# A change to a kernel

A Trainium2 kernel in raw Bass. Each change is traced through the code before it is run; then its result is given, and at the end why.

## The inputs

From the reference program:

~~~python
D_MODEL = 1024
BATCH = 1
SEQ = 1024
DEPTH = 1
DEC_BATCH = 1
DEC_SEQ = 32
PAST_LEN = 1024
CHUNK = 64
Q_BLOCK = 128
HEAD_DIM = 64
FOX_HEADS = 8
DSA_HEADS = 8
DSA_KV_HEADS = 2
IDX_HEADS = 4
IDX_DIM = 64
IDX_TOPK_MAX = 256
ROPE_THETA = 500000.0
ROT_DIM = HEAD_DIM // 4
FOX_WIDTH = FOX_HEADS * HEAD_DIM
DSA_WIDTH = DSA_HEADS * HEAD_DIM
DSA_KV_WIDTH = DSA_KV_HEADS * HEAD_DIM
MIX_WIDTH = FOX_WIDTH + DSA_WIDTH
D_FF = -(-8 * D_MODEL // (3 * 256)) * 256
ALPHA = (2 * DEPTH) ** 0.25
BETA = (8 * DEPTH) ** -0.25
LN_EPS = 1e-5
FORGET_BIAS_INIT = 3.0
IN_SIZES = (FOX_WIDTH, FOX_WIDTH, FOX_WIDTH, FOX_HEADS,
            DSA_WIDTH, DSA_KV_WIDTH, DSA_KV_WIDTH, IDX_HEADS * IDX_DIM, IDX_DIM, IDX_HEADS)
IN_WIDTH = sum(IN_SIZES)
IN_VALUE_PARTS = (2, 6)
kernel_name = "fox_dsa_hybrid_stream_step"
_drawn_inputs = setup_inputs
def setup_inputs(seed: int = 0) -> dict:
    key = jax.random.key(seed)
    ks = jax.random.split(key, 20)
    f32 = jnp.float32
    n = lambda k, s: jax.random.normal(k, s, f32)
    x_prompt = n(ks[0], (BATCH, SEQ, D_MODEL))
    x_sample = n(ks[1], (DEC_BATCH, DEC_SEQ, D_MODEL))
    cache_fox_k = n(ks[2], (DEPTH, DEC_BATCH, PAST_LEN, FOX_HEADS, HEAD_DIM))
    cache_fox_v = n(ks[3], (DEPTH, DEC_BATCH, PAST_LEN, FOX_HEADS, HEAD_DIM)) * BETA
    cache_fox_logf = jax.nn.log_sigmoid(FORGET_BIAS_INIT + n(ks[4], (DEPTH, DEC_BATCH, PAST_LEN, FOX_HEADS)))
    cache_dsa_k = n(ks[5], (DEPTH, DEC_BATCH, PAST_LEN, DSA_KV_HEADS, HEAD_DIM))
    cache_dsa_v = n(ks[6], (DEPTH, DEC_BATCH, PAST_LEN, DSA_KV_HEADS, HEAD_DIM)) * BETA
    cache_idx_k = n(ks[7], (DEPTH, DEC_BATCH, PAST_LEN, IDX_DIM))
    col_scale = jnp.concatenate([jnp.full((sz,), BETA if i in IN_VALUE_PARTS else 1.0, f32)
                                 for i, sz in enumerate(IN_SIZES)])
    w_in = n(ks[8], (DEPTH, D_MODEL, IN_WIDTH)) * D_MODEL ** -0.5 * col_scale
    b_forget = FORGET_BIAS_INIT + 0.5 * n(ks[9], (DEPTH, FOX_HEADS))
    w_out = n(ks[10], (DEPTH, MIX_WIDTH, D_MODEL)) * MIX_WIDTH ** -0.5 * BETA
    ln1_g = 1.0 + 0.05 * n(ks[11], (DEPTH, D_MODEL))
    ln1_b = 0.02 * n(ks[12], (DEPTH, D_MODEL))
    w_gate = n(ks[13], (DEPTH, D_MODEL, D_FF)) * D_MODEL ** -0.5
    w_up = n(ks[14], (DEPTH, D_MODEL, D_FF)) * D_MODEL ** -0.5 * BETA
    w_down = n(ks[15], (DEPTH, D_FF, D_MODEL)) * D_FF ** -0.5 * BETA
    ln2_g = 1.0 + 0.05 * n(ks[16], (DEPTH, D_MODEL))
    ln2_b = 0.02 * n(ks[17], (DEPTH, D_MODEL))
    return {"x_prompt": x_prompt, "x_sample": x_sample,
            "cache_fox_k": cache_fox_k, "cache_fox_v": cache_fox_v, "cache_fox_logf": cache_fox_logf,
            "cache_dsa_k": cache_dsa_k, "cache_dsa_v": cache_dsa_v, "cache_idx_k": cache_idx_k,
            "w_in": w_in, "b_forget": b_forget, "w_out": w_out, "ln1_g": ln1_g, "ln1_b": ln1_b,
            "w_gate": w_gate, "w_up": w_up, "w_down": w_down, "ln2_g": ln2_g, "ln2_b": ln2_b}
def setup_inputs(seed=0):
    import zlib
    import numpy as np
    out = dict(_drawn_inputs(seed))
    spreads = {}
    factors = {'cache_fox_k': 2.694,
     'cache_fox_logf': 8.0,
     'cache_dsa_k': 3.407,
     'cache_idx_k': 3.069,
     'ln1_b': 2.841,
     'ln2_b': 2.88}
    for name, (base, spread) in spreads.items():
        noise = np.random.default_rng([zlib.crc32(name.encode()), seed]).standard_normal(out[name].shape)
        drawn = base * np.exp(spread * noise) if base else spread * noise
        out[name] = __import__('jax').numpy.asarray(drawn.astype(out[name].dtype))
    for name, factor in factors.items():
        out[name] = (out[name] * factor).astype(out[name].dtype)
    return out
~~~

## The kernel

This version passes the check below. Parts that the changes do not touch are left out, as marked.

~~~python
import concourse.bass as bass
from concourse import mybir
F32 = mybir.dt.float32
F32R = mybir.dt.float32r
BF16 = mybir.dt.bfloat16
FP16 = mybir.dt.float16
I32 = mybir.dt.int32
I8 = mybir.dt.int8
I16 = mybir.dt.int16
U16 = mybir.dt.uint16
ALU = mybir.AluOpType
ACT = mybir.ActivationFunctionType
P = 128
D = 1024
KD = D // P
SEQ, NEW, PAST = 1024, 32, 1024
ROWS = SEQ + NEW
NT = SEQ // P
TILES = [(t, t * P, P) for t in range(NT)] + [(NT, SEQ, NEW)]
KEYS_S = PAST + NEW
HD = 64
FOX_H, DSA_H, KV_H, IDX_H = 8, 8, 2, 4
# ... lines 23 to 26 left out
D_FF = -(-8 * D // (3 * 256)) * 256
# ... lines 28 to 43 left out
SEG = []
# ... lines 45 to 50 left out
NSEG = len(SEG)
# ... lines 52 to 62 left out
        self.nc, self.at, self.end = nc, start, end
# ... lines 64 to 130 left out
    return sum(n for _, n in GROUPS[g][1])
UNITS = []
for _g, (_name, _, _tr) in enumerate(GROUPS):
# ... lines 134 to 147 left out
    for part in (lower, upper):
# ... lines 149 to 154 left out
def project(nc, d, c):
    from contextlib import ExitStack
    with ExitStack() as ctx:
        def sem(name):
            return ctx.enter_context(nc.semaphore(name))
# ... lines 160 to 175 left out
        half = tr + (rest - tr) // 2
# ... lines 177 to 180 left out
        relu = [a(f"relu{s}", [P, KEYS_S], F32) for s in range(2)]
        past_ik = a("past_ik", [P, PAST], F32)
        b = Places(nc, half, rest)
        iT_hi = b("iT_hi", [P, 3, ROWS], F32R)
        iT_lo = b("iT_lo", [P, 3, ROWS], F32R)
        iT_new = b("iT_new", [P, 3, NEW], F32)
# ... lines 187 to 192 left out
        iwff = pl("iwff", [P, NT + 1, IDX_H + FOX_H], F32)
# ... lines 194 to 209 left out
        sides = pl("sides", [P, NSEG], F32)
        most = pl("most", [P, NSEG], F32)
        konst = pl("konst", [P, NSEG], F32)
        top_value = pl("top_value", [P, NSEG], F32)
        top_key = pl("top_key", [P, NSEG], F32)
        bias_new = pl("bias_new", [FOX_H, NEW], F32)
        score, ident = c["score"], c["ident"]
        pj = ctx.enter_context(nc.psum_tensor("pj", [P, 2, 512], F32))
        pi = ctx.enter_context(nc.psum_tensor("pi", [P, 6 * 512], F32))
        allowed, lowered, offset = (pi[:, c0:c0 + NSEG] for c0 in (1024, 1032, 1040))
# ... lines 220 to 229 left out
        i_qk, i_relu, i_sum = sem("i_qk"), sem("i_relu"), sem("i_sum")
# ... lines 231 to 244 left out
        def hi_plane(j):
            _, at, rows, L = SEG[j]
            return score[0:rows, at:at + L].bitcast(I16)[:, 0:L]
        def lo_plane(j):
            _, at, rows, L = SEG[j]
            return score[0:rows, at:at + L].bitcast(U16)[:, L:2 * L]
        def key(j):
            _, at, rows, L = SEG[j]
            return score[0:rows, at:at + L]
        def above(j):
            buf = key_buf[:, :].bitcast(F32) if MASKED.index(j) % 2 else above_buf[:, :]
            return buf[0:SEG[j][2], 0:SEG[j][3]]
        def side(j):
            _, at, rows, L = SEG[j]
            return score[0:rows, at:at + L].bitcast(BF16)[:, 0:L]
        def flags(i, j):
            at = i * KEYS_S
            return key_buf[0:SEG[j][2], :].bitcast(BF16)[:, at:at + SEG[j][3]]
        def ranks(j):
            if j % 2 and j > 1 or j == NSEG - 1:
                return w_raw[0:SEG[j][2], :, :].rearrange("p k n -> p (k n)")[:, 0:SEG[j][3]]
            at = 512 if j == 1 else 0
            return pi[0:SEG[j][2], at:at + SEG[j][3]]
        def junk(j):
            rows, L = SEG[j][2:]
            if j == NSEG - 1:
                return key_buf[0:rows, :].bitcast(I8)[:, 3072:3072 + L]
            return pi[0:rows, 0:L]
        def marks(i, j):
            at = i * 896
            return key_buf[0:SEG[j][2], :].bitcast(BF16)[:, at:at + SEG[j][3]]
# ... lines 276 to 279 left out
        def bank(u, rows, n):
            b = bank_number(u)
            at = 512 * ((b + 1) % 6)
            return pj[0:rows, b, 0:n] if b < 2 else pi[0:rows, at:at + n]
# ... lines 284 to 287 left out
        def stage_value(i):
            return sum({"dkv": 32, "fq": 0}.get(GROUPS[UNITS[STAGED[j]][0]][0], 16)
# ... lines 290 to 294 left out
        MASKED = ON_ACT[0] + ON_ACT[1] + ON_DVE[0] + ON_DVE[1]
        def ready_in_slot(u):
# ... lines 297 to 303 stand in the diff
        FILLERS = range(last + 1, last + 1 + len(IDX) // PARTS)
        AFTER = range(FILLERS[-1] + 1, len(UNITS))
        @block.sync
        def _(sp):
# ... lines 308 to 329 left out
            for r in range(2):
                sp.dma_start(past_ik[r * HD:(r + 1) * HD, :], d["past_ikT"]).then_inc(past_loaded, 16)
            n_out = 0
            for g in range(NG):
# ... lines 334 to 336 left out
                for u in OF_GROUP[g]:
                    _, t, ch = UNITS[u]
                    if GROUPS[g][2]:
# ... lines 340 to 345 left out
                        continue
# ... lines 347 to 354 left out
                    if u not in STAGED:
                        continue
# ... lines 357 to 381 left out
            sp.dma_start(d["bias_s"][:, PAST:KEYS_S], bias_new[:, :]).then_inc(bias_stored, 16)
# ... lines 383 to 389 left out
        def _(act):
# ... lines 391 to 397 left out
            def copy_out(u):
# ... lines 399 to 401 left out
                if u in STAGED:
                    i = STAGED.index(u)
                    if i >= NSTAGE:
                        act.wait_ge(stage_free[i % NSTAGE], stage_value(i - NSTAGE))
                        if STAGED[i - NSTAGE] in TRANS:
# ... lines 407 to 413 stand in the diff
                    nc.scalar.activation(stage[i % NSTAGE][:, :], bank(u, P, TC), ACT.Copy, scale=sc)
                    nc.scalar.activation(hi[:, m, ch * TC:(ch + 1) * TC], bank(u, P, TC), ACT.Copy,
# ... lines 416 to 418 left out
                if name == "ix":
                    if t == 0:
                        act.wait_ge(consts, 5)
                    nc.scalar.copy(iwff[0:rows, t, :], bank(u, rows, IX + IDX_H + FOX_H)[:, IX:])
# ... lines 423 to 426 left out
            def index_hi():
                for t, r0, rows in TILES:
                    act.wait_ge(i_tr, t + 1)
                    src = pi[:, (t % 6) * 512:(t % 6) * 512 + 3 * P].rearrange("p (a r) -> p a r", a=3)
                    nc.scalar.copy(iT_hi[:, :, r0:r0 + rows], src[:, :, 0:rows]).then_inc(i_hi, 1)
            def planes(j):
                rows, L = SEG[j][2:]
                act.wait_ge(key_done, j + 1)
                halves = key_buf[0:rows, 0:L]
                nc.scalar.copy(hi_plane(j), halves.bitcast(I16)[:, 1:2 * L:2])
                nc.scalar.copy(lo_plane(j), halves.bitcast(U16)[:, 0:2 * L:2]).then_inc(planes_done, 1)
            def index_relu():
                act.wait_ge(z_done, 1)
# ... lines 440 to 456 stand in the diff
            nc.scalar.copy(most[:, 0:1], want[:, 0:1])
            act.wait_ge(w0_loaded, 16)
# ... lines 459 to 483 left out
            def count(plane, j, bias, into):
# ... lines 485 to 487 left out
                rows, col = SEG[j][2], slice(COL[j], COL[j] + 1)
# ... lines 489 to 491 left out
            act.wait_ge(i_relu, len(IDX))
            act.wait_ge(planes_done, NSEG)
            for p, plane in enumerate((hi_plane, key)):
                for r in range(BITS):
                    for part in range(2):
                        act.wait_ge(aim[part], aims(p, r))
                        for j in ON_ACT[part]:
                            if p == 1 and r == 0:
                                act.wait_ge(rest_done, 6 if j == NSEG - 1 else MASKED.index(j) + 1)
                            count(plane, j, candidate, cnt)
                        evacuate((p * (BITS + 1) + r) * 2 + part)
                if p == 0:
                    act.wait_ge(top_set, 1)
                    for i, j in enumerate(MASKED):
# ... lines 506 to 508 left out
                        nc.scalar.activation(above(j), hi_plane(j), ACT.Identity, scale=65536.0,
                                             bias=top_value[0:SEG[j][2], col]).then_inc(above_done, 1)
# ... lines 511 to 513 left out
            for j in range(NSEG):
                rows = SEG[j][2]
# ... lines 516 to 521 left out
        def _(pool):
# ... lines 523 to 533 left out
            nc.gpsimd.memset(iwff[:, :, :], 0.0).then_inc(consts, 1)
# ... lines 535 to 543 left out
            def rope(view, t, rows, heads):
# ... lines 545 to 547 left out
                for out, x, y in ((ra, x1, co), (rb, x2, si), (rc, x2, co), (rd, x1, si)):
                    nc.gpsimd.tensor_tensor(out[0:rows, 0:heads, :], x, y, ALU.mult).then_inc(rope_step, 1)
# ... lines 550 to 557 left out
            for g in range(NG):
# ... lines 559 to 561 left out
                for u in OF_GROUP[g]:
                    _, t, ch = UNITS[u]
                    if GROUPS[g][2]:
# ... lines 565 to 570 left out
                        continue
                    if u not in ROPED:
                        continue
                    rows = TILES[t][2]
                    pool.wait_ge(unit_out, u + 1)
                    if name == "ix":
                        view, heads = ix_row[0:rows, t, 0:IX].rearrange("p (h e) -> p h e", e=HD), IDX_H + 1
# ... lines 578 to 595 left out
        def _(pe):
            def unit(u, ks=range(KD)):
# ... lines 598 to 600 left out
                if ks[0] == 0:
                    if u and u == OF_GROUP[g][0]:
                        pe.wait_ge(w_lo_done, g + 1)
                    if before_in_bank(u) is not None:
                        pe.wait_ge(unit_out, before_in_bank(u) + 1)
                    if bank_number(u) >= 2 and u >= AFTER[0]:
                        pe.wait_ge(i_relu, len(IDX))
                for k in ks:
# ... lines 609 to 622 left out
                if ks[-1] == KD - 1:
                    mm.then_inc(unit_done, 1)
            def index_transposes():
                pe.wait_ge(consts, 5)
                for t, r0, rows in TILES:
# ... lines 628 to 631 left out
                    for a_ in range(3):
                        mm = nc.tensor.transpose(pi[:, o + a_ * P:o + a_ * P + rows],
                                                 ix_row[0:rows, t, a_ * P:(a_ + 1) * P], ident[0:rows, 0:rows])
                    mm.then_inc(i_tr, 1)
            def index_scores():
# ... lines 637 to 662 stand in the diff
            for first in (0, TOGETHER):
                for k in range(KD):
                    for u in range(first, first + TOGETHER):
# ... lines 666 to 675 left out
            for t, r0, rows in TILES:
                mm = nc.tensor.transpose(pi[0:FOX_H, r0:r0 + rows], c["logf"][0:rows, t, :], ident[0:rows, 0:rows])
# ... lines 678 to 682 left out
        def _(dve):
            def key_of(j):
                t, at, rows, L = SEG[j]
                bits, k = score[0:rows, at:at + L].bitcast(I32), key_buf[0:rows, 0:L]
# ... lines 687 to 713 left out
            did(nc.vector.tensor_tensor(zf[:, :, :], iwff[:, :, IDX_H:IDX_H + FOX_H],
                                        bf[:, :].unsqueeze(1).broadcast_to((P, NT + 1, FOX_H)), ALU.add))
            settled()
            nc.vector.scalar_tensor_tensor(az[:, :, :], zf[:, :, :], -1.0, zf[:, :, :], ALU.mult, ALU.max)\
                .then_inc(z_done, 1)
            for t, r0, rows in TILES:
                dve.wait_ge(i_hi, t + 1)
                src = pi[:, (t % 6) * 512:(t % 6) * 512 + 3 * P].rearrange("p (a r) -> p a r", a=3)
                nc.vector.tensor_tensor(iT_lo[:, :, r0:r0 + rows], src[:, :, 0:rows],
                                        f32(iT_hi[:, :, r0:r0 + rows]), ALU.subtract).then_inc(i_lo, 1)
            dve.wait_ge(i_lo, NT + 1)
            nc.vector.tensor_tensor(iT_new[:, :, :], f32(iT_hi[:, :, SEQ:ROWS]), f32(iT_lo[:, :, SEQ:ROWS]),
                                    ALU.add).then_inc(i_new, 1)
# ... lines 727 to 744 stand in the diff
                    key_of(j)
            def one(j, x):
                return x[0:SEG[j][2], COL[j]:COL[j] + 1]
# ... lines 748 to 765 left out
            def move(p, r, part):
                cols, b = SETS[part], 2.0 ** (BITS - 1 - r)
                dve.wait_ge(step, n[0])
                nc.vector.scalar_tensor_tensor(candidate[:, cols], reached[:, cols], b, lowered[:, cols], ALU.mult,
# ... lines 770 to 805 left out
            for j in range(NSEG):
                did(nc.vector.memset(konst[:, j:j + 1], TOPK - SEG[j][3] / 2))
# ... lines 808 to 811 left out
            for j in range(NSEG):
                on_act = j in ON_ACT[0] + ON_ACT[1]
                did(nc.vector.memset(allowed[:, COL[j]:COL[j] + 1], float(SEG[j][3] - (2 if on_act else 1) * TOPK)))
            aim_first(-2.0 ** 15)
            settled()
            dve.wait_ge(planes_done, NSEG)
            search(0, hi_plane)
            settled()
            nc.vector.tensor_scalar(top_value[:, :], top_key[:, :], -65536.0, None, ALU.mult).then_inc(top_set, 1)
# ... lines 821 to 824 left out
            dve.wait_ge(rest_done, NSEG)
# ... lines 826 to 829 left out
            for j0 in range(0, NSEG, 2):
                pair = range(j0, min(NSEG, j0 + 2))
# ... lines 832 to 835 left out
                for s in range(5):
                    for i, j in enumerate(pair):
                        rows, L = SEG[j][2:]
# ... lines 839 to 844 left out
                        dve.wait_ge(step, n[0] - (len(pair) - 1))
# ... lines 846 to 856 left out
                        else:
                            nc.vector.tensor_scalar(key(j), e, 0.0, -BIG, ALU.is_le, ALU.mult).then_inc(ranked, 1)
# ... lines 859 to 871 left out
    def __init__(self, tile, head, keys, sample=False):
        self.tile, self.head, self.keys, self.sample = tile, head, keys, sample
# ... lines 874 to 877 left out
        self.keys = max(it.keys for it in items)
# ... lines 879 to 888 left out
        self.batch, self.part, self.at = batch, part, at
# ... lines 890 to 901 left out
        for batch, part in parts:
# ... lines 903 to 929 left out
    before = list(reversed(batches[0].items))
# ... lines 931 to 935 left out
        it.after = [o for o in items[:n] if o.sample or it.sample or o.small == it.small][-1:]
# ... lines 937 to 967 left out
        after = batches[batch.b + 2]
# ... lines 969 to 983 left out
    for _ in range(count):
        nc.tensor.matmul(out, left, right, start=True, stop=True)
def attention(nc, ctx, pl, exps, scales, c, tag, batches, parts_of_steps, ahead, source, loads, pe_first, act_first, dve_first, logits, bias,
              sample_values, sample_cols, places, out_sample, sp_beside=None, act_beside=None, pool_beside=None,
              dve_beside=None, pe_between=None, act_between=None, dve_between=None, spread=False, idle=(0, 0, 0)):
    def sem(name):
        return ctx.enter_context(nc.semaphore(f"{tag}_{name}"))
    ident = c["ident"]
    steps, slots, before, items = plan(batches, parts_of_steps, ahead)
# ... lines 993 to 1023 left out
        at = 1024 if it.small else 0
# ... lines 1025 to 1054 left out
    def _(pe):
# ... lines 1056 to 1062 left out
        def transposes(x):
# ... lines 1064 to 1073 left out
            else:
                for y in x.pieces:
                    keys = slice(y.part * P, (y.part + 1) * P)
# ... lines 1077 to 1177 left out
    def _(pool):
        scaled = [0]
        def values(g):
            i = groups.index(g)
            if scaled[0]:
                pool.wait_ge(normed, scaled[0])
            if i >= 2:
                pool.wait_ge(pv_done, batches[closes[groups[i - 2]]].last.k + 1)
            v = source(pool, g)
            nc.gpsimd.tensor_copy(v_parts[g % 2][:, :, 0:HD], v).then_inc(v_hi_done, 1)
            pool.wait_ge(v_hi_done, i + 1)
            nc.gpsimd.tensor_tensor(v_parts[g % 2][:, :, HD:2 * HD], v, f32(v_parts[g % 2][:, :, 0:HD]),
                                    ALU.subtract).then_inc(v_lo_done, 1)
        for batch in batches:
# ... lines 1192 to 1202 left out
            for out, _, scale in places(batch):
                if scaled[0]:
                    pool.wait_ge(normed, scaled[0])
                nc.gpsimd.tensor_tensor(out, out, scale(scales), ALU.mult).then_inc(normed, 1)
# ... lines 1207 to 1267 left out
def fox(nc, d, c):
    from contextlib import ExitStack
    with ExitStack() as ctx:
        def sem(name):
            return ctx.enter_context(nc.semaphore(name))
# ... lines 1273 to 1279 left out
        k1 = Places(nc, c["rest"] + 2 * KD * ROWS * 4 + 4 * KD * 256, c["end"])
# ... lines 1281 to 1349 left out
        def loads(sp, b):
# ... lines 1351 to 1363 left out
            elif b == 1:
                stack_head(sp, 3)
                sp.wait_ge(c_done, 4)
                sp.dma_start(d["bias_s"][:, 0:PAST], bias_s[:, :]).then_inc(bias_stored, 16)
# ... lines 1368 to 1392 left out
        def pe_between(pe, i):
            in_wait({1: 13, 3: 7}.get(i, 0))
        def dve_first(dve):
# ... lines 1396 to 1408 left out
            nc.vector.tensor_tensor_scan(bias_s[:, 0:PAST - 1][:, ::-1], lf_past[:, 1:PAST][:, ::-1],
                                         lf_past[:, 1:PAST][:, ::-1], 0.0, ALU.add, ALU.bypass).then_inc(c_done, 1)
# ... lines 1411 to 1417 left out
        def logits(pe, it, out):
            if not it.sample:
                pe.wait_ge(*((stacked_odd, 48 * (it.head // 2 + 1)) if it.head % 2 else (stacked_even, 96 * (it.head // 2 + 1))))
                q, k_hi, k_lo = stacked(it.head)
                qs = slice(it.tile * P, (it.tile + 1) * P)
                for k0 in range(0, it.keys, 512):
                    ks = slice(k0, min(it.keys, k0 + 512))
# ... lines 1425 to 1460 left out
MIX_ORDER = [1, 5, 2, 6, 3, 7, 0, 4, NT]
# ... lines 1462 to 1476 left out
        _, r0, rows = TILES[t]
        sp.dma_start(c["q_row"][0:rows, t, :], d["dq"][r0:r0 + rows, :]).then_inc(c["loaded"][t], 16)
def dsa(nc, d, c):
    from contextlib import ExitStack
    with ExitStack() as ctx:
        def sem(name):
            return ctx.enter_context(nc.semaphore(name))
# ... lines 1484 to 1502 left out
        mT, mix_s, ident, score, corner = c["mT"], c["mix_s"], c["ident"], c["score"], c["corner"]
        half = NT // 2
# ... lines 1505 to 1514 left out
        def loads(sp, b):
# ... lines 1516 to 1528 left out
            for j in range(4):
                sp.dma_start(mask_s[j * NEW:(j + 1) * NEW, :], score[0:NEW, at:at + KEYS_S]).then_inc(late_loaded, 16)
# ... lines 1531 to 1657 left out
        def logits(pe, it, out):
            g = it.head // 4
            if not it.sample:
                qs = slice(it.tile * P, (it.tile + 1) * P)
                for k0 in range(0, it.keys, 512):
                    ks = slice(k0, min(it.keys, k0 + 512))
# ... lines 1664 to 1669 left out
            for k0 in list(range(0, PAST, 512)) + [PAST]:
                k1 = min(k0 + 512, KEYS_S)
# ... lines 1672 to 1704 left out
        _, first_row, _ = TILES[MIX_ORDER[0]]
        first_cols = slice(first_row, first_row + P)
        both = max(b.b for b in batches if not b.sample and b.items[0].tile == MIX_ORDER[0])
# ... lines 1708 to 1714 left out
        def act_beside(act, slot):
# ... lines 1716 to 1722 left out
            if n == M_FIRST:
                act.wait_ge(S["sems"]["pv_done"], batches[NT - 1].last.k + 1)
                act.wait_ge(S["sems"]["normed"], 2 * (both + 1))
# ... lines 1726 to 1742 left out
class Norm:
# ... lines 1744 to 1766 left out
    def half(self, t, h):
# ... lines 1768 to 1798 left out
def mix_out(nc, d, c, sem, pp, t_rows):
# ... lines 1800 to 1820 left out
    py = pp[:, 4:8, :].rearrange("p b n -> p (b n)")
# ... lines 1822 to 1872 left out
        for half in range(2):
# ... lines 1874 to 1920 left out
    def vector(dve, beside):
        for n, p in enumerate(order_of_places):
            rows, t = TILES[MIX_ORDER[p]][2], MIX_ORDER[p]
            if p == NT:
# ... lines 1925 to 1927 left out
                nc.vector.scalar_tensor_tensor(y, y, ALPHA, ys[0:NEW, :], ALU.mult, ALU.add).then_inc(pre_done, 1)
# ... lines 1929 to 1931 left out
            else:
# ... lines 1933 to 1939 left out
                nc.vector.scalar_tensor_tensor(y, x_row[p % 2][:, :], ALPHA, py[:, 1024 * (p % 2):1024 * (p % 2) + D],
                                               ALU.mult, ALU.add).then_inc(pre_done, 1)
# ... lines 1942 to 1945 left out
NB = D_FF // (2 * P)
# ... lines 1947 to 1954 left out
S_OUT = 2 * NB + 3
# ... lines 1956 to 1963 left out
W_AT = {"T1": 0, "T3": 1, "T4": 2, "T2": 3}
OPENS = [True, False, True, True, False, False, True]
# ... lines 1966 to 1973 stand in the diff
    return s + 1 - sum(1 for p in range(2, 7) if p * NB + NB - 1 < s)
def added_at(p, i, k):
# ... lines 1976 to 1998 left out
def copied(name, j, part=None):
# ... lines 2000 to 2012 left out
def mix_and_ffn(nc, d, c):
    from contextlib import ExitStack
    with ExitStack() as ctx:
        def sem(name):
            return ctx.enter_context(nc.semaphore(name))
# ... lines 2018 to 2049 left out
        for name, at in (("T1", [gated_at + j * 2 * D for j in range(4)]),
                         ("T2", [c["x_row0_at"], c["x_row0_at"] + 2 * D, c["ln1_gain_at"], c["ln1_gain_at"] + 2 * D])):
# ... lines 2052 to 2068 left out
        at = Places(nc, gated_at, spare_at)
# ... lines 2070 to 2085 left out
        (t_loaded, t_stored, s_stored), (t_loaded_at, t_stored_at, s_stored_at) = c["loaded"][6:9], c["loaded_at"][6:9]
# ... lines 2087 to 2096 left out
        NM = 2 * NB
        NP = NM * NQ
# ... lines 2099 to 2107 left out
        def s_block(name):
            half = int(name[2]) - 1
            x = pp[:, int(name[1]) - 1, 0:KH * NEW].rearrange("p (a r) -> p a r", r=NEW)
            return x[:, :, 16 * half:16 * half + 16].rearrange("p a (c r) -> p a c r", c=2)
# ... lines 2112 to 2116 left out
        def weight(m, name):
# ... lines 2118 to 2126 left out
        def _(sp):
# ... lines 2128 to 2138 left out
            def store_s(b):
                sp.wait_ge(s_summed, 4 * (b + 1))
                sp.dma_start(d["down_a"][A_AT["S1"]:A_AT["S4"] + 1, b].rearrange("i p n -> p i n"),
                             s_parts[b == NB - 1][:, :, :])\
                    .then_inc(s_stored, 16)
            def load_t(n):
# ... lines 2145 to 2158 stand in the diff
                    .then_inc(t_stored, 16)
            def load_step(s):
                p, b = s // NB, s % NB
                left, right, _ = DOWN[p]
                if s >= RAWS:
                    sp.wait_ge(lo_done, s - RAWS + 1)
                else:
                    sp.wait_ge(*[(w_lo_done, NP - NQ), (product_done, NP - NQ + 3), (w_lo_done, NP), (product_done, NP - NQ + 6)][s])
                if left[0] == "S":
                    sp.wait_ge(s_stored, s_stored_at + 16 * (b + 1))
                else:
                    sp.wait_ge(a_stored, 48 * (b + 1))
                raw, loaded = raws[s % RAWS], raw_loaded[s % RAWS]
                sp.dma_start(raw[:, 0:4 * P], d["down_a"][A_AT[left], b]).then_inc(loaded, 16)
                if wide(s):
                    f = 2 * b + p
                    sp.dma_start(raw[:, 4 * P:12 * P], d["w_down"][f * P:(f + 1) * P, :]).then_inc(loaded, 16)
                elif right == "B22":
                    f = 2 * b + 1
                    sp.dma_start(raw[:, 4 * P:8 * P], d["w_down"][f * P:(f + 1) * P, 512:D]).then_inc(loaded, 16)
                else:
                    sp.wait_ge(t_stored, t_stored_at + 32 * (b + 1))
                    sp.dma_start(raw[:, 4 * P:8 * P], d["down_w"][W_AT[right], b]).then_inc(loaded, 16)
# ... lines 2182 to 2190 left out
            for m in range(NM):
                if m % 2 == 0 and m:
                    store_a(m // 2 - 1)
# ... lines 2194 to 2211 stand in the diff
            load_step(7)
            for s in range(8, STEPS):
                load_step(s)
# ... lines 2215 to 2222 left out
            for i, t in enumerate(LN_ROUND[1]):
                for half in range(2):
                    sp.wait_ge(shifted_done, 2 * i + half + 1)
                    cols = slice(512 * half, 512 * half + 512)
# ... lines 2227 to 2229 left out
        def _(pe):
# ... lines 2231 to 2259 left out
            def products(n, q, chunks=(0, 1), ks=range(KH)):
                _, name, to = SCHEME[q]
                opens = q in (0, 1, 3, 5)
                for k in ks:
                    wh, wl = w_hi[n % 2][:, k, :], w_lo[n % 2][:, k, :]
                    for i, (l, x) in enumerate([(wh, hi), (wh, lo), (wl, hi)]):
                        for ch in chunks:
# ... lines 2267 to 2301 left out
            products(3, 2, ks=range(KH // 2, KH)).then_inc(product_done, 1)
# ... lines 2303 to 2310 left out
            products(4, 4, ks=range(KH // 2, KH)).then_inc(product_done, 1)
# ... lines 2312 to 2344 left out
            def before_tile(p, i):
                if p == 0:
                    pe.wait_ge(*((c11_done, NB) if i < 2 else (u3_done, NM)))
                elif p == 1:
                    pe.wait_ge(added, added_at(0, i, 2))
                elif p == 2:
                    pe.wait_ge(*((c12_done, NM) if i < 2 else (sample_out, 3)))
# ... lines 2352 to 2368 left out
            def sample_product(s):
# ... lines 2370 to 2372 left out
                if s == 0:
                    pe.wait_ge(c21_done, NM)
# ... lines 2375 to 2400 left out
        def _(act):
            def split(n):
# ... lines 2403 to 2414 left out
                nc.scalar.copy(w_hi[n % 2][:, :, :], weight(m, name)).then_inc(w_hi_done, 1)
# ... lines 2416 to 2496 left out
            def split_step(s):
# ... lines 2498 to 2503 left out
                elif before % NB == NB - 1 and not wide(before):
                    act.wait_ge(tile_done, 4 * (before // NB + 1))
# ... lines 2506 to 2508 left out
            for s in range(STEPS):
# ... lines 2510 to 2512 left out
                elif s == 3:
                    act.wait_ge(s_kept, NB)
                    act.wait_ge(c12_done, NM)
                    nc.scalar.copy(a_pair[:, :, 0:NEW], a_s[:, :, :]).then_inc(pair_hi, 1)
                elif s == S_OUT:
                    act.wait_ge(use_done, 2 * NB)
                    act.wait_ge(c12_done, NM)
# ... lines 2520 to 2522 left out
        def _(pool):
# ... lines 2524 to 2533 left out
            def times(b, name, i):
                pool.wait_ge({"C22": c22_done, "C21": c21_done, "C12": c12_done}[name], 2 * b + 2)
                pool.wait_ge(silu_done, 4 * b + 4)
                nc.gpsimd.tensor_tensor(of_gated(name), of_gated(name), other[:, :], ALU.mult).then_inc(times_up, 1)
# ... lines 2538 to 2573 left out
            for m in range(1, NM):
# ... lines 2575 to 2585 left out
            last_of(NB - 1)
# ... lines 2587 to 2591 left out
        def _(dve):
            def mix_weights(m, names):
                dve.wait_ge(w_loaded[m % 2], w_at[m % 2] + 16 * (m // 2 + 1))
                for name in names:
# ... lines 2596 to 2601 left out
                    nc.vector.tensor_tensor(mixed[name][:, :, :], weight(m, x), weight(m, z), op).then_inc(w_mixed, 1)
# ... lines 2603 to 2607 left out
            def sum_activations(b):
                dve.wait_ge(times_up, 3 * (b + 1))
                dve.wait_ge(c11_done, b + 1)
                if b == NB - 1:
# ... lines 2612 to 2616 left out
                def part(i):
                    return s_parts[b == NB - 1][:, i - 1, :].rearrange("p (c n) -> p c n", c=2)
                a11, a12, a21, a22 = (prompt(of_gated(x)) for x in ("C11", "C21", "C12", "C22"))
                for i, (out, left, right, op) in enumerate(((part(1), a21, a22, ALU.add), (part(3), a11, a21, ALU.subtract),
                                                            (part(2), part(1), a11, ALU.subtract),
                                                            (part(4), a12, part(2), ALU.subtract))):
                    if i >= 2:
# ... lines 2624 to 2630 stand in the diff
                        dve.wait_ge(t_summed, 4 * n + i)
                    nc.vector.tensor_tensor(out, left, right, ALU.subtract).then_inc(t_summed, 1)
            def lows(name, j):
# ... lines 2634 to 2674 left out
            for m in range(NM):
# ... lines 2676 to 2678 left out
                if up:
                    dve.wait_ge(silu_done, 4 * b + 1)
                    dve.wait_ge(product_done, n + 3)
                    nc.vector.tensor_tensor(two(of_gated("C11")), two(of_gated("C11")), area("X"), ALU.mult)\
# ... lines 2683 to 2688 stand in the diff
                nc.vector.tensor_tensor(two(u3[:, :]), area("Y"), two(p1[:, :]), ALU.add).then_inc(u3_done, 1)
                dve.wait_ge(u3_done, m + 1)
                if not up and b >= 1:
                    dve.wait_ge(a_stored, 48 * b)
                if up and b >= 1:
# ... lines 2694 to 2701 stand in the diff
                if up:
                    dve.wait_ge(times_up, 3 * b + 1)
                nc.vector.tensor_tensor(two(other[:, :] if up else of_gated("C21")), two(u3[:, :]), area("V"), ALU.subtract)\
# ... lines 2705 to 2712 stand in the diff
                if up:
                    dve.wait_ge(times_up, 3 * b + 2)
                nc.vector.tensor_tensor(two(other[:, :] if up else of_gated("C12")), area("Z"), two(u2[:, :]), ALU.add)\
                    .then_inc(c12_done, 1)
            def add(p, i):
                dve.wait_ge(tile_done, 4 * p + i + 1)
                if p == 0:
                    dve.wait_ge(rows_moved, 48)
                for k, (t0, half) in enumerate(ADDED[p]):
                    o, new = y[:, t0 + i, 512 * half:512 * half + 512], pp[:, DOWN[p][2] + i, :]
                    before = added_before(p, (t0, half))
                    if before is None:
                        ins = nc.vector.scalar_tensor_tensor(o, o, ALPHA, new, ALU.mult, ALU.add)
                    else:
                        dve.wait_ge(added, added_at(before, i, ADDED[before].index((t0, half))))
                        ins = nc.vector.tensor_tensor(o, o, new, ALU.subtract if p == 6 else ALU.add)
                    ins.then_inc(added, 1)
            def half_moments(p, i, t0, half):
                dve.wait_ge(added, added_at(p, i, ADDED[p].index((t0, half))))
                norm.half(t0 + i, half)
            def add_samples():
                o = y[0:NEW, NT, :].rearrange("p (h n) -> p h n", h=2)
                dve.wait_ge(use_done, 2 * NB)
                for half in range(2):
                    nc.vector.scalar_tensor_tensor(o[:, half, :], o[:, half, :], ALPHA, pp[0:NEW, 6 + half, :], ALU.mult,
# ... lines 2738 to 2746 left out
            def shift_rows(t, n):
                dve.wait_ge(centred_done, t - 3)
                for half in range(2):
                    cols = slice(512 * half, 512 * half + 512)
                    norm.shifted(dve, t, y[:, t, cols], cols, n).then_inc(shifted_done, 1)
            for s in range(2, STEPS):
# ... lines 2753 to 2757 left out
                elif s == 4:
                    sum_activations(NB - 1)
                elif s == NB + 3:
# ... lines 2761 to 2768 left out
                elif s == 4 * NB + 3:
                    for i in range(4):
                        add(3, i)
                for p, at in ((1, S_SCALE + 1), (2, 3 * NB + 4), (4, 5 * NB + 3)):
                    i = s - at
                    if 0 <= i < 4:
                        add(p, i)
                        if p == 1:
                            half_moments(1, i, 0, 0)
# ... lines 2778 to 2787 stand in the diff
                add(6, i)
                half_moments(6, i, 4, 0)
                norm.gather(dve, t)
                norm.centred(dve, t, y[:, t, :]).then_inc(centred_done, 1)
                shift_rows(t, 5 + i)
_OUTS = {"y": (ROWS, D), "fkT": (FOX_H * HD, ROWS), "fv": (ROWS, FOX_H * HD), "logf": (ROWS, FOX_H),
         "dk": (ROWS, KV_H * HD), "dv": (ROWS, KV_H * HD), "ik": (ROWS, HD)}
_SCRATCH = {"dq": (ROWS, DSA_H * HD), "negc": (FOX_H, SEQ), "bias_s": (FOX_H, KEYS_S)}
def kernel(**inputs):
# ... lines 2797 to 2805 left out
    arrays = {
# ... lines 2807 to 2810 left out
        "past_fkT": i["cache_fox_k"][0, 0].reshape(PAST, -1).T, "past_fv": i["cache_fox_v"][0, 0].reshape(PAST, -1),
        "past_logfT": i["cache_fox_logf"][0, 0].T, "past_dkT": i["cache_dsa_k"][0, 0].reshape(PAST, -1).T,
        "past_dv": i["cache_dsa_v"][0, 0].reshape(PAST, -1), "past_ikT": i["cache_idx_k"][0, 0].T,
# ... lines 2814 to 2832 left out
~~~

## The check

Each version is built for the chip and then run in the instruction-level simulator with its race detector on. The run must end, and the outputs must be finite and agree with the reference within bounds. A version can fail by a data race, a semaphore race, a deadlock, NaN or inf, wrong values, a read of memory that it has not written, or a refusal by the build. The simulator fills memory that was never written with NaN and refuses most reads of bytes that still belong to an earlier tile.

## Change 1, to the kernel above

~~~diff
--- before.py
+++ after.py
@@ -297,7 +297,15 @@
             k = u - AFTER[0]
             rows = sum(not GROUPS[UNITS[v][0]][2] for v in AFTER)
             return (4 * min(k, rows) + 5 * max(0, k - rows) + 4) // 3
-        IDX = [(j, h) for j in range(NSEG) for h in range(IDX_H)]
+        def chunks(j):
+            L = SEG[j][3]
+            if j == NSEG - 1:
+                return [(0, 512), (512, PAST), (PAST, KEYS_S)]
+            n = -(-L // 512)
+            return [(i * L // n, (i + 1) * L // n) for i in range(n)]
+        IDX = [(j, k, pair) for j in range(NSEG) for k in chunks(j) for pair in range(IDX_H // 2)]
+        def index_bank(n, half):
+            return pi[:, 1024 * (n % 3) + 512 * half:1024 * (n % 3) + 512 * half + 512]
         last = OF_GROUP[1][IX_GAP]
         BEFORE, BETWEEN = range(last), last
         PIECES = range(len(IDX) // PARTS * PARTS)
@@ -407,7 +415,7 @@
                             act.wait_ge(t_lo_done, TRANS.index(STAGED[i - NSTAGE]) + 1)
                 if GROUPS[g][2]:
                     if u == TRANS[0]:
-                        act.wait_ge(i_sum, len(IDX))
+                        act.wait_ge(i_sum, 2 * len(IDX))
                     hi = c["kT_hi"] if name == "fk" else c["qT_hi"]
                     m = 2 * ((g - FK) % 2) + t
                     sc = 1.0 if name == "fk" else SCALE
@@ -440,17 +448,17 @@
                 nc.scalar.activation(az[:, :, :], az[:, :, :], ACT.Exp, scale=-1.0).then_inc(l_done, 1)
                 act.wait_ge(l_done, 1)
                 nc.scalar.activation(lz[:, :, :], az[:, :, :], ACT.Ln, bias=1.0).then_inc(l_done, 1)
-                for n, (j, h) in enumerate(IDX):
-                    _, _, rows, L = SEG[j]
+                for n, (j, (k0, k1), pair) in enumerate(IDX):
+                    rows, w = SEG[j][2], k1 - k0
                     act.wait_ge(i_qk, n + 1)
                     if n >= 2:
-                        act.wait_ge(i_sum, n - 1)
-                    o = 1536 * (n % 2)
-                    nc.scalar.activation(relu[n % 2][0:rows, 0:L], pi[0:rows, o:o + L], ACT.Relu)\
-                        .then_inc(i_relu, 1)
+                        act.wait_ge(i_sum, 2 * (n - 1))
+                    both = pi[0:rows, 1024 * (n % 3):1024 * (n % 3) + 1024].rearrange("p (h n) -> p h n", h=2)
+                    nc.scalar.activation(relu[n % 2][0:rows, 0:2 * w].rearrange("p (h n) -> p h n", h=2), both[:, :, 0:w],
+                                         ACT.Relu).then_inc(i_relu, 1)
                     if n in PIECES[PARTS - 1::PARTS]:
                         take(FILLERS[n // PARTS])
-                    if h == 1 and j >= 1:
+                    if k0 == 0 and pair == 1 and j >= 1:
                         planes(j - 1)
                 planes(NSEG - 1)
             act.wait_ge(step, 1)
@@ -637,26 +645,22 @@
                 pe.wait_ge(i_lo, NT + 1)
                 pe.wait_ge(i_new, 1)
                 pe.wait_ge(past_loaded, 32)
-                for n, (j, h) in enumerate(IDX):
-                    t, _, rows, L = SEG[j]
-                    if n >= 2:
-                        pe.wait_ge(i_relu, n - 1)
-                    o = 1536 * (n % 2)
-                    part, q = slice(HD * (h % 2), HD * (h % 2) + HD), h // 2
+                halves = [slice(HD * r, HD * r + HD) for r in range(2)]
+                for n, (j, (k0, k1), q) in enumerate(IDX):
+                    t, w = SEG[j][0], k1 - k0
+                    if n >= 3:
+                        pe.wait_ge(i_relu, n - 2)
                     if t < NT:
-                        qs = slice(t * P, t * P + P)
-                        for k0 in range(0, L, 512):
-                            ks = slice(k0, min(L, k0 + 512))
-                            out = pi[:, o + ks.start:o + ks.stop]
-                            nc.tensor.matmul(out, iT_hi[part, q, qs], iT_hi[part, 2, ks], start=True, stop=False)
-                            nc.tensor.matmul(out, iT_hi[part, q, qs], iT_lo[part, 2, ks], start=False, stop=False)
-                            mm = nc.tensor.matmul(out, iT_lo[part, q, qs], iT_hi[part, 2, ks], start=False, stop=True)
+                        qs, ks = slice(t * P, t * P + P), slice(k0, k1)
+                        for x, y in ((iT_hi, iT_hi), (iT_hi, iT_lo), (iT_lo, iT_hi)):
+                            for r, part in enumerate(halves):
+                                mm = nc.tensor.matmul(index_bank(n, r)[:, 0:w], x[part, q, qs], y[part, 2, ks],
+                                                      start=y is iT_hi and x is iT_hi, stop=x is iT_lo)
                     else:
-                        for k0 in range(0, PAST, 512):
-                            nc.tensor.matmul(pi[0:NEW, o + k0:o + k0 + 512], iT_new[part, q, :],
-                                             past_ik[part, k0:k0 + 512], start=True, stop=True)
-                        mm = nc.tensor.matmul(pi[0:NEW, o + PAST:o + KEYS_S], iT_new[part, q, :],
-                                              iT_new[part, 2, :], start=True, stop=True)
+                        for r, part in enumerate(halves):
+                            keys = past_ik[part, k0:k1] if k0 < PAST else iT_new[part, 2, :]
+                            mm = nc.tensor.matmul(index_bank(n, r)[0:NEW, 0:w], iT_new[part, q, :], keys, start=True,
+                                                  stop=True)
                     mm.then_inc(i_qk, 1)
                     if n in PIECES:
                         unit(FILLERS[n // PARTS], range(KD)[n % PARTS * KD // PARTS:(n % PARTS + 1) * KD // PARTS])
@@ -727,18 +731,21 @@
             dve.wait_ge(l_done, 2)
             nc.vector.scalar_tensor_tensor(c["logf"][:, :, :], zf[:, :, :], 0.0, lz[:, :, :], ALU.min,
                                            ALU.subtract).then_inc(logf_done, 1)
-            for i, (j, h) in enumerate(IDX):
+            for i, (j, (k0, k1), pair) in enumerate(IDX):
                 t, at, rows, L = SEG[j]
+                w = k1 - k0
                 dve.wait_ge(i_relu, i + 1)
-                w = iwff[0:rows, t, h:h + 1]
-                out, r = score[0:rows, at:at + L], relu[i % 2][0:rows, 0:L]
-                if h == 0:
-                    nc.vector.tensor_scalar(out, r, w, 0.0, ALU.mult, ALU.add).then_inc(i_sum, 1)
-                    continue
-                dve.wait_ge(i_sum, i)
-                nc.vector.scalar_tensor_tensor(out, r, w, out, ALU.mult, ALU.add).then_inc(i_sum, 1)
-                if h == IDX_H - 1:
-                    dve.wait_ge(i_sum, i + 1)
+                for r in range(2):
+                    h = 2 * pair + r
+                    weight = iwff[0:rows, t, h:h + 1]
+                    out, x = score[0:rows, at + k0:at + k1], relu[i % 2][0:rows, r * w:(r + 1) * w]
+                    if h == 0:
+                        nc.vector.tensor_scalar(out, x, weight, 0.0, ALU.mult, ALU.add).then_inc(i_sum, 1)
+                        continue
+                    dve.wait_ge(i_sum, 2 * i + r)
+                    nc.vector.scalar_tensor_tensor(out, x, weight, out, ALU.mult, ALU.add).then_inc(i_sum, 1)
+                if k1 == L and pair == 1:
+                    dve.wait_ge(i_sum, 2 * i + 2)
                     if t < NT:
                         did(nc.vector.memset(score[0:CHUNK, at + L - CHUNK:at + L], LOWEST))
                         settled()
@@ -1966,8 +1973,6 @@
 TILE_BY_TILE = [4, 0, 0, 3, 0, 0, LATE]
 ADDED = [[(0, 1), (4, 0), (4, 1)], [(0, 0)], [(0, 1)], [(4, 1)], [(0, 1)], [(4, 0), (4, 1)], [(4, 0)]]
 STEPS = 7 * NB
-T_OF = {m: (m - 2,) for m in range(2, 2 * NB - 2)}
-T_OF[2 * NB - 2], T_OF[2 * NB - 1] = (2 * NB - 4, 2 * NB - 3), (2 * NB - 2, 2 * NB - 1)
 def wide(s):
     return s < 2 * NB
 def uses_up_to(s):
@@ -2145,14 +2150,14 @@
                 if n < 2:
                     sp.wait_ge(rows_moved, 16)
                 else:
-                    sp.wait_ge(t_stored, t_stored_at + 16 * t_issued[0])
+                    sp.wait_ge(t_stored, t_stored_at + 16 * (n - 1))
+                if n:
+                    sp.wait_ge(t_loaded, t_loaded_at + 32 * n)
                 b, at = n // 2, n % 2 * 2 * P
                 for f in range(2):
                     rows = d["w_down"][(2 * b + f) * P:(2 * b + f + 1) * P, :].rearrange("p (h n) -> p h n", h=2)
                     sp.dma_start(t_parts[n % 2][:, 2 * f:2 * f + 2, :], rows[:, :, at:at + 2 * P]).then_inc(t_loaded, 16)
-            t_issued = [0]
             def store_t(n):
-                t_issued[0] += 1
                 sp.wait_ge(t_summed, 4 * (n + 1))
                 b, at = n // 2, n % 2 * 2 * P
                 sp.dma_start(d["down_w"][:, b, :, at:at + 2 * P].rearrange("i p n -> p i n"), t_parts[n % 2][:, :, :])\
@@ -2194,18 +2199,24 @@
                     store_s(m // 2 - 1)
                 if m == NM - 1:
                     load_step(0)
-                for n in T_OF.get(m, ()):
-                    store_t(n)
-                for n in T_OF.get(m + 1, ()):
-                    load_t(n)
+                if m:
+                    store_t(m - 1)
                 if m + 2 < NM:
                     load(m + 2)
+                if m == 0:
+                    load_t(0)
+                if m + 1 < NM:
+                    load_t(m + 1)
+            load_step(1)
+            store_t(NM - 1)
+            load_step(2)
+            load_step(3)
             sp.wait_ge(s_stored, s_stored_at + 16 * (NB - 1))
             sp.dma_start(y[:, 6:NT, :], d["kept"][2:4].rearrange("t p n -> p t n")).then_inc(rows_moved, 16)
+            load_step(4)
+            load_step(5)
             sp.wait_ge(t_stored, t_stored_at + 16 * NM)
             sp.dma_start(y[:, 4:6, :], d["kept"][0:2].rearrange("t p n -> p t n")).then_inc(rows_moved, 16)
-            for s in range(1, 6):
-                load_step(s)
             store_a(NB - 1)
             load_step(6)
             store_s(NB - 1)
@@ -2624,7 +2635,7 @@
                         dve.wait_ge(s_summed, 4 * b + 2 * i - 3)
                     nc.vector.tensor_tensor(out, left, right, op).then_inc(s_summed, 1)
             def sum_weights(n):
-                dve.wait_ge(t_loaded, t_loaded_at + 32 * (next(x[-1] for x in T_OF.values() if n in x) + 1))
+                dve.wait_ge(t_loaded, t_loaded_at + 32 * (n + 1))
                 b11, b12, b21, b22 = (t_parts[n % 2][:, i, :] for i in range(4))
                 for i, (out, left, right) in enumerate(((b11, b12, b11), (b12, b22, b12), (b22, b22, b11), (b21, b22, b21))):
                     if i >= 2:
@@ -2683,6 +2694,8 @@
                         .then_inc(c11_done, 1)
                 if m and m + 1 < NM:
                     mix_weights(m + 1, ("S1", "S2", "S3"))
+                elif m:
+                    sum_weights(m - 1)
                 if m and not up:
                     sum_activations(b - 1)
                 dve.wait_ge(product_done, n + 5)
@@ -2694,8 +2707,8 @@
                     dve.wait_ge(times_up, 3 * b)
                 nc.vector.tensor_tensor(two(other[:, :] if up else of_gated("C22")), area("Z"), two(u3[:, :]), ALU.add)\
                     .then_inc(c22_done, 1)
-                for x in T_OF.get(m, ())[:1]:
-                    sum_weights(x)
+                if m:
+                    sum_weights(m if m == NM - 1 else m - 1)
                 if m == NM - 1:
                     lower_step(0)
                 dve.wait_ge(product_done, n + 6)
@@ -2705,8 +2718,6 @@
                     .then_inc(c21_done, 1)
                 if m + 1 < NM:
                     mix_weights(m + 1, ("S4",) if m else ("S1", "S2", "S3", "S4"))
-                for x in T_OF.get(m, ())[1:]:
-                    sum_weights(x)
                 if m == NM - 1:
                     lower_step(1)
                 dve.wait_ge(product_done, n + 7)
@@ -2778,10 +2789,14 @@
                         elif p == 4:
                             half_moments(4, i, 0, 1)
                             norm.gather(dve, i)
+                if s in (STEPS - 5, STEPS - 3):
+                    i = (s - STEPS + 5) // 2
+                    add(5, i)
+                    half_moments(5, i, 4, 1)
                 if 5 * NB + 5 <= s and (s - 5 * NB) % 2 and (s - 5 * NB - 5) // 2 < 4:
                     i = (s - 5 * NB - 5) // 2
                     scale_rows(i, 1 + i)
-            for i in range(4):
+            for i in (2, 3):
                 add(5, i)
                 half_moments(5, i, 4, 1)
             for i, t in enumerate(LN_ROUND[1]):
~~~

### Trace

1. Hunks in order.
 - `IDX`: items become (segment, key chunk, head pair). `index_bank` names banks of `pi` by n % 3 and half. `PIECES`, `FILLERS` and `AFTER` follow from `len(IDX)`.
 - ACT: the `i_sum` target before `TRANS[0]` doubles; the relu reads two banks into `relu[n % 2]`.
 - PE: row halves interleave over two banks, with an `i_relu` wait from n = 3.
 - DVE: two sums per item into a chunk of `score`.
 - `T_OF` goes. SP `load_t`/`store_t`, the tail loads and the `y` restores are reordered. DVE `sum_weights` moves.
 - DVE: `add(5, 0)` and `add(5, 1)` move into the step loop.

2. PSUM banks. Item n owns `pi` columns 1024*(n%3) to +1024, hence banks 0-1, 2-3, 4-5, then 0-1 again at n = 3. Every chunk is at most 512 wide: L = 640 would give (0,320),(320,640), and the sample segment gives 512, 512, 32. Each output stays in one bank. Could PE overwrite a bank still being read? At n = 3, `pe.wait_ge(i_relu, n - 2)` asks for 1, which is the relu of item 0; at n = 10 it asks for 8, the relu of item 7. For n < 3 the earlier users are the index transposes, closed by `pe.wait_ge(i_lo, NT + 1)`, as each `i_lo` follows its `i_hi`.

3. Row tiles. Heads of a pair sit on partitions 0-63 and 64-127, so the matmuls are in different row tiles. The Trainium skill's PSUM page says different row tiles may not access one bank at the same time. Half r always writes `index_bank(n, r)`, so the two tiles use different banks, and bank reuse at n + 3 is behind the relu. The start flag is set only for the (hi, hi) term and stop only for x = `iT_lo`; each bank holds one open group, so the whole-bank clear harms nothing. The single `mm.then_inc(i_qk, 1)` sits on the last matmul; the Trainium skill's TensorE page states that matmuls complete in program order, so it covers half 0 too.

4. Relu buffers. ACT writes 2*w ≤ 1024 columns of a buffer of `KEYS_S` = 1056. Reuse: at n = 2, `i_sum` ≥ 2 means both sums of item 0; at n = 9, 16 means items 0 to 7, and item 7 is the earlier owner of `relu[1]`. The view `both[:, :, 0:w]` matches the output shape [rows, 2, w]. Bytes from w to 512 of a bank are never read. ACT may read PSUM across banks by the advanced-details page of the Trainium skill.

5. DVE sums. Item i, half r: `h = 2 * pair + r`, in line with the old `q = h // 2`, `part = h % 2`. For h = 0 the `continue` leaves only the inner trip. Otherwise `i_sum` ≥ 2*i + r names exactly every earlier sum: item 0 half 1 waits for 1, item 1 half 0 for 2. The final block fires at `k1 == L and pair == 1`, the last item of the segment in the nesting order, after 2*i + 2. The first write of each chunk is the h = 0 `tensor_scalar`, so no accumulation meets unwritten bytes. ACT's last-user wait is 2*len(IDX), the full total.

6. Is there a cycle through `planes`? ACT calls `planes(j - 1)` after the relu of (j, first chunk, pair 1). It needs `key_done` j, which DVE reaches after the relus of segment j-1, all earlier in ACT order. It closes.

7. Fillers. `FILLERS` covers len(IDX)//PARTS units, PE runs complete groups of PARTS pieces, and ACT takes at the last piece. A unit that is no longer a filler falls into `AFTER`, from which waits and `ready_in_slot` are computed. Lines defining `PARTS`, `bank_number` and the evacuation are left out, so slot counts cannot be checked. The printed guard `bank_number(u) >= 2 and u >= AFTER[0]` waits for all relus before `pi` is reused.

8. T pipeline. `D_FF` = 2816, NB = 11, NM = 22. SP at m issues `store_t(m - 1)` then `load_t(m + 1)`. m = 0: loads 0 and 1, the second behind t_loaded 32. m = 1: store 0 waits for t_summed 4, then load 2 waits for t_stored 16 and t_loaded 64. m = 20: store 19, then load 21 waits for 320, stores 0 to 19, the last owner of slot 1 included. m = 21: store 20; store 21 follows the loop. DVE runs `sum_weights(0)` at m = 1, 19 at m = 20, then 20 and 21 in m = 21. Each index occurs once and in order, which the `4 * n + i` waits need. Loads are serialised, so 32*(n+1) cannot be met by another load's increments; likewise each t_stored wait equals everything issued.

9. Does SP's new order deadlock? SP at m waits in `store_t(m - 1)` for DVE's iteration m, after c22. That point needs weights for m+1 (`load(m + 1)` issued at SP m-1), `load_t(m - 1)` from SP m-2, and `a_stored` 48*b from `store_a` earlier in the same m. Nothing behind the wait is needed. Iteration 21 needs `load_t(21)`, issued at SP m = 20.

10. Tail. `load_step(1)` to `(3)` keep their w_lo/product waits, and run before the restores now. `load_step(4)` and `(5)` need lo_done 1 and 2, that is `lower_step(0)` and `lower_step(1)` in DVE's iteration 21, whose inputs are loaded earlier. The restore of `y[:, 4:6]` keeps t_stored 16*NM and that of `y[:, 6:NT]` keeps s_stored 16*(NB-1). `add(0, i)` waits for rows_moved 48, issued once step 5 is loaded and before `load_step(6)`; `lower_step` calls up to 5 do not need it. Where `raws` lie is left out; the printed waits of steps 1 to 3 are on `w_lo_done` and `product_done`, not on the T parts, whose guard is the t_stored wait on the restore.

11. `add(5, ...)`. STEPS = 77, so tiles 0 and 1 run at s = 72 and 74. Could `tile_done` 21 or 22 depend on later DVE steps? Pass 5 ends at step 65. `add(4, ...)` runs at s = 58 to 61 and the last `scale_rows` at s = 66, so the order of `added` stays 4, 5, 6 and `added_at` still holds; the trailing loop covers 2 and 3.

12. Forecast. No printed access is left unordered. The riskiest new access is the pair of row tiles writing concurrently, closed by `index_bank(n, r)`; next is the slot reuse in `load_t`, closed by `16 * (n - 1)`. What remains is hidden: the filler count and the evacuation slots, and the place of `raws`. A pass is expected.

Verdict before the run: it passes the check (chance of passing: 80 in 100).

### Result

The version passed the check. It also gave the right result on a Trainium2 chip.

## Why change 1 passed

A near version deadlocked:

~~~text
DeadlockException: Deadlock detected!
simulate(): machine quiescent with 10 timeline(s) still parked — deadlock:
  Core 0: DVE waits for an instruction of its own.
  Core 0: DVE is stuck at I-18645 (BNStats, kernel.py:1775): added (Sem247) is 35 and must be >= 37. DVE I-18659 (TensorTensor, kernel.py:2739) would add 1, but comes 8 instructions after this wait, on the same engine; 4 more instructions would add to it.
  Core 0: PE is stuck at I-18720 (EventSemaphore, just after kernel.py:2375): barrier_Pool_Activation_PE_DVE_SP_release (Sem97) is 0 and must be >= 1. PL I-18727 (EventSemaphore) would add 4, but comes 10 instructions after I-17251, where PL is stuck.
[cut]
~~~

From that version to this one:

~~~diff
--- before.py
+++ after.py
@@ -2797,8 +2797,8 @@
                     i = (s - 5 * NB - 5) // 2
                     scale_rows(i, 1 + i)
+            for i in (2, 3):
+                add(5, i)
+                half_moments(5, i, 4, 1)
             for i, t in enumerate(LN_ROUND[1]):
-                if i < 2:
-                    add(5, 2 + i)
-                    half_moments(5, 2 + i, 4, 1)
                 add(6, i)
                 half_moments(6, i, 4, 0)
~~~

The place most easily broken is the moved tail of `add(5, ...)`. `half_moments` waits `dve.wait_ge(added, added_at(p, i, ...))`, one semaphore counted on the engine that also raises it, so DVE must issue the adds in the order the targets assume: pass 5 whole before pass 6.

From `ADDED`, four tiles a pass, `added` gains 12, 4, 4, 4 and 4: 28 after pass 4, 36 after pass 5, 37 after `add(6, 0)`. In the passing version `add(5, 0)` and `add(5, 1)` run at steps 72 and 74 (32), and `for i in (2, 3):` finishes pass 5 (36). `add(6, 0)` then makes 37, the value its `half_moments` wants.

The near version put `add(5, 2 + i)` inside the last loop, before `add(6, i)`. After `add(5, 2)` the count is 34, after `add(6, 0)` 35. `half_moments(6, 0, 4, 0)` then waits for 37, while `add(5, 3)` stands behind it on DVE. The message says this: `added` is 35 and must be >= 37. One add is named and 4 more follow: two from `add(5, 3)`, three from the rest of pass 6. The body of `added_at` is left out; 37 in the message confirms pass order. The rule comes from code and message: an engine cannot meet a wait by its own later increment.

The trace in hindsight. Step 11 decided it: "the order of `added` stays 4, 5, 6 and `added_at` still holds; the trailing loop covers 2 and 3". It did not count 36 and 37, and step 12 ranked the row tiles first.

Step 3 "The start flag is set only for the (hi, hi) term" describes the prompt tiles; the sample branch sets start and stop on its single matmul, which still leaves one group per bank.

Step 8 "each t_stored wait equals everything issued" holds for `load_t` and for the restore of `y[:, 4:6]`, but not for every wait. The `load_step` wait is `32 * (b + 1)`, 32 at b = 0, with 352 issued; the restore's `16 * NM` wait comes earlier.

Step 9 "for DVE's iteration m, after c22" fails at m = 21: `sum_weights(20)` stands before the c22 write.

Step 10 "issued once step 5 is loaded": it follows that load's issue, with no wait for landing.

Steps 7 and 10 left fillers and `raws` open; the simulator and chip runs show no fault there.

To carry over. When calls that raise a counting semaphore are moved or interleaved on the engine that also waits on it, recount the value at each wait in the new program order against the order its target formula assumes.
